# A change to a kernel

A Trainium2 kernel in raw Bass. Each change is traced through the code before it is run; then its result is given, and at the end why.

## The inputs

From the reference program:

~~~python
D_MODEL = 2048
BATCH = 1
SEQ = 256
DEPTH = 1
PLE_DIM = 256
A_HEADS = 16
A_KV_GROUPS = 4
A_REP = A_HEADS // A_KV_GROUPS
HEAD_DIM = 64
A_WIDTH = A_HEADS * HEAD_DIM
A_KV_WIDTH = A_KV_GROUPS * HEAD_DIM
CMP_LEN = 32
CMP_STRIDE = 16
CMP_RATIO = CMP_LEN // CMP_STRIDE
SEL_BLOCK = 64
SEL_TOP_N = 16
WINDOW = 512
Q_BLOCK = 128
FORCE_BONUS = 1000.0
B_WIDTH = D_MODEL // 2
B_GROUPS = 8
B_GROUP_DIM = B_WIDTH // B_GROUPS
B_CHUNK = 128
N_BRANCHES = 2
NEG = -1e30
EPS = 1e-6
IN_SPLITS = [A_WIDTH,
             6 * A_KV_WIDTH,
             3 * A_HEADS,
             A_WIDTH,
             2 * B_WIDTH,
             B_WIDTH,
             N_BRANCHES * D_MODEL]
IN_WIDTH = int(sum(IN_SPLITS))
SPLIT_IDX = [int(c) for c in np.cumsum(IN_SPLITS)[:-1]]
DEPTH_2 = 2
N_META = 16
GRID_W = 64
EPS_2 = 1e-5
N_EVEN = (DEPTH_2 + 1) // 2
N_ODD = DEPTH_2 // 2
SSD_HEAD_DIM = 64
SSD_WIDTH = D_MODEL
SSD_HEADS = SSD_WIDTH // SSD_HEAD_DIM
SSD_GROUPS = 8
SSD_STATE = 128
def setup_inputs(seed=0):
    out = dict(first_inputs(seed))
    for name, value in second_inputs(seed + 1).items():
        if name != "x":
            out[name + "_2"] = value
    return out
def setup_inputs(seed=0):
    import zlib
    import numpy as np
    out = dict(_drawn_inputs(seed))
    spreads = {}
    factors = {'cmp_pe_k': 8.0,
     'cmp_w1_k': 3.673,
     'cmp_w2_k': 3.627,
     'cmp_pe_v': 5.703,
     'ln_v_g': 7.526,
     'ln_v_b': 8.0,
     'sgu_b': 4.974,
     'e_norm_g_2': 3.155,
     'e_conv_b_2': 3.18,
     'e_ssd_norm_g_2': 4.87,
     'e_dw_b_2': 7.323,
     'e_ln_g_2': 8.0,
     'e_ln_b_2': 8.0,
     'o_norm_g_2': 8.0,
     'o_rpb_2': 8.0,
     'final_norm_g_2': 22.166,
     'e_D_2': 37.911}
    for name, (base, spread) in spreads.items():
        noise = np.random.default_rng([zlib.crc32(name.encode()), seed]).standard_normal(out[name].shape)
        drawn = base * np.exp(spread * noise) if base else spread * noise
        out[name] = __import__('jax').numpy.asarray(drawn.astype(out[name].dtype))
    for name, factor in factors.items():
        out[name] = (out[name] * factor).astype(out[name].dtype)
    return out
~~~

## The kernel

This version passes the check below. Parts that the changes do not touch are left out, as marked.

~~~python
from contextlib import ExitStack
import concourse.bass as bass
from concourse import mybir
F = mybir.dt.float32
R = mybir.dt.float32r
ALU = mybir.AluOpType
ACT = mybir.ActivationFunctionType
AX = mybir.AxisListType
ds = bass.ds
P = 128
D = 2048
DT = D // P
S1 = 256
META = 16
T2 = S1 + META
HD = 64
NEG = -1e30
UNITS = 32
HEADS, GROUPS = 16, 4
CMP_LEN, CMP_STRIDE = 32, 16
NC = S1 // CMP_STRIDE - 1
AW = HEADS * HD
# ... lines 23 to 26 left out
SH, SG, SN = 32, 8, 128
K5, K31 = 5, 31
EPS2 = 1e-5
GRID = 64
KH, KWIN = 4, 16
# ... lines 32 to 42 left out
R_CW = R_DW + K31
# ... lines 44 to 88 left out
class Steps:
    def __init__(self, eng, sem):
        self.eng, self.sem, self.n = eng, sem, 0
    def do(self, ins):
        ins.then_inc(self.sem, 1)
        self.n += 1
    def sync(self, back=0):
        self.eng.wait_ge(self.sem, self.n - back)
def build(nc, A, out):
    with ExitStack() as ctx:
# ... lines 99 to 101 left out
        def S(name):
            if name not in sems:
                sems[name] = ctx.enter_context(nc.semaphore(name))
            return sems[name]
# ... lines 106 to 110 left out
        RES = sb("residual", [P, DT, T2])
        PC = sb("param_cols", [P, DT, NROW])
        ident = sb("ident", [P, P])
# ... lines 114 to 119 left out
        nslopes = sb("nslopes", [P, HEADS])
        gates = sb("gates", [P, 2, 3 * HEADS])
        small = sb("small", [P, 64])
        Dcol = sb("d_cols", [P, DT])
        AN = 20352
        arena = sb("arena", [P, AN])
        ps = ctx.enter_context(nc.psum_tensor("ps", [P, 8, 512], F))
        def ar(off, *dims):
            n = 1
            for d in dims:
                n *= d
            assert off + n <= AN, (off, dims)
            v = arena[:, off:off + n]
            if len(dims) == 1:
                return v
            names = "abcd"[:len(dims)]
            kw = {names[i]: dims[i] for i in range(len(dims))}
            return v.rearrange(f"p ({' '.join(names)}) -> p {' '.join(names)}", **kw)
        SQX = ar(16724, 2, 4, T2)
        xnat = ar(0, 2, D)
        PR = ar(11392, D)
# ... lines 141 to 151 stand in the diff
        KB = ar(18900, 2, NC, CMP_LEN)
        VCB = ar(14400, 2, 512)
        Pc = ar(15424, 2, HEADS, NC)
        PcT = ar(15904, 2, 2, P)
        BC = ar(16416, 2, HEADS, NC)
        MC = ar(16896, 2, HEADS, NC)
        KCD = ar(17376, GROUPS, NC)
        VCN = ar(17440, S1)
        hid = ar(17700, 2, NC)
        dcb = ar(18060, 2, NC)
        dc_i = ar(18100, 2 * NC)
# ... lines 163 to 166 left out
        ZA = ar(13440, 8, S1)
# ... lines 168 to 183 left out
        GU = ar(0, DT, T2)
# ... lines 185 to 188 left out
        ROWS = ar(q, 2, 2, 2, T2)
        TRI = ar(q, 2, 3, T2)
        q += 2176
        SEG = ar(q, 2, 1088)
# ... lines 193 to 215 left out
        SO = ar(q + 12 * T2, 2, 2, T2)
# ... lines 217 to 219 left out
        MW = ar(q + 768, GRID)
# ... lines 221 to 247 left out
        hi_ready, half_done = S("hi_ready"), S("half_done")
        lo_sem = {"dve": S("lo_dve"), "pool": S("lo_pool")}
        acc_free = S("acc_free")
# ... lines 251 to 272 left out
        def load_stream(sp_eng, name, between=None):
# ... lines 274 to 276 left out
            for i in range(s.chunks):
                r = row + 8 * (i % per)
                at = col + 256 * (i // per)
# ... lines 280 to 282 left out
        def split_hi(act, c, n):
# ... lines 284 to 290 left out
            nc.scalar.activation(half_view(whi[c % 2], c, n), half_view(raw[c % RING], c, n), ACT.Copy).then_inc(hi_ready, 1)
# ... lines 292 to 365 left out
        def split_op_act(act, name, src, hi, per, free_at=0, only=None):
# ... lines 367 to 369 left out
            for g in range(n) if only is None else [only]:
                act.wait_ge(src_ready, g0 + g + 1)
                nc.scalar.activation(hi(g), src(g), ACT.Copy).then_inc(mh_ready, 1)
# ... lines 373 to 399 left out
        def norm_dve(dve, v, name, NT, eps, bank=4, width=D):
            e = NORM[name]
            for g in range(4):
                dve.wait_ge(norm_sq, 4 * e + g + 1)
                nc.vector.tensor_tensor(SQX[:, g % 2, 0:2, 0:NT], SQX[:, g % 2, 0:2, 0:NT], SQX[:, g % 2, 2:4, 0:NT],
                                        ALU.add).then_inc(norm_half, 1)
            dve.wait_ge(norm_sqfree, 4 * e + 4)
            nc.vector.tensor_scalar(ms[:, 0:NT], ps[:, bank, 0:NT], 1.0 / width, eps, ALU.mult,
                                    ALU.add).then_inc(norm_ms, 1)
# ... lines 409 to 411 left out
        def apply_dve(dve, v, name, src, row, NT, off=0, dst=None):
            g0, _ = SPL[name]
            at = (lambda g: SQX[:, g % 2, :, 0:NT]) if dst is None else dst
            for g in range(5):
                if g < 4:
                    if g >= 2 and dst is None:
                        dve.wait_ge(ml_ready, g0 + g - 1)
                    for t in range(4):
                        ins = nc.vector.scalar_tensor_tensor(
                            out=at(g)[:, t, :], in0=src(g)[:, t, :], scalar=PC[:, 4 * g + t, row:row + 1],
                            in1=rstd[:, 0:NT], op0=ALU.mult, op1=ALU.mult)
                    ins.then_inc(src_ready, 1)
# ... lines 424 to 427 left out
        def _(sp_eng):
# ... lines 429 to 474 left out
            def load_bias(H):
                e = H % 6
                sp_eng.wait_ge(S("bias_used"), max(0, 2 * (H // 2) - 4) + SEED)
# ... lines 478 to 488 left out
            for i in range(s.chunks):
                r, at = 8 * (i % 2), 256 * (i // 4) + (D if i % 4 < 2 else 0)
# ... lines 491 to 501 left out
        def _(pool):
# ... lines 503 to 516 left out
            for h in range(HEADS):
                sl = 2.0 ** (-8.0 * (h + 1) / HEADS)
                nc.gpsimd.memset(slopes[:, h:h + 1], sl)
                ins = nc.gpsimd.memset(nslopes[:, h:h + 1], -sl)
            ins.then_inc(S("slopes_ready"), 1)
# ... lines 522 to 533 left out
            pool.wait_ge(ml_ready, sum(SPL["h1"]))
            dci = dc_i.bitcast(mybir.dt.int32).rearrange("p (a n) -> p a n", a=2)
            g.do(nc.gpsimd.iota(dci, pattern=[[P, 2], [-CMP_STRIDE, NC]], base=-(CMP_LEN - 1), channel_multiplier=1))
            dmi = DMi.bitcast(mybir.dt.int32)
            g.do(nc.gpsimd.iota(dmi[:, 0:P], pattern=[[-1, P]], base=0, channel_multiplier=1))
            g.do(nc.gpsimd.iota(dmi[:, P:384], pattern=[[-1, S1]], base=P, channel_multiplier=1))
            g.do(nc.gpsimd.memset(MC, 1.0))
            g.do(nc.gpsimd.memset(VCB, 0.0))
            g.sync()
            g.do(nc.gpsimd.tensor_copy(dcb, dci))
            g.do(nc.gpsimd.affine_select(out=MC, in_=MC, compare_op=ALU.is_ge, fill=0.0, base=-(CMP_LEN - 1),
                                         pattern=[[P, 2], [0, HEADS], [-CMP_STRIDE, NC]], channel_multiplier=1))
            g.do(nc.gpsimd.tensor_copy(DM, dmi))
            g.sync()
            big = -NEG * 256.0
            g.do(nc.gpsimd.affine_select(out=DM[:, 0:P], in_=DM[:, 0:P], compare_op=ALU.is_ge, fill=big, base=0,
                                         pattern=[[-1, P]], channel_multiplier=1))
            g.do(nc.gpsimd.affine_select(out=DM[:, P:384], in_=DM[:, P:384], compare_op=ALU.is_ge, fill=big, base=P,
                                         pattern=[[-1, S1]], channel_multiplier=1))
            g.do(nc.gpsimd.tensor_tensor(
                BC, dcb.unsqueeze(2).to_broadcast([P, 2, HEADS, NC]),
                nslopes[:, :].unsqueeze(1).unsqueeze(3).to_broadcast([P, 2, HEADS, NC]), ALU.mult))
            g.sync()
            g.do(nc.gpsimd.affine_select(out=BC, in_=BC, compare_op=ALU.is_ge, fill=NEG, base=-(CMP_LEN - 1),
                                         pattern=[[P, 2], [0, HEADS], [-CMP_STRIDE, NC]], channel_multiplier=1))
            g.sync()
            pool.sem_inc(S("masks_ready"), 1)
            side("qb")
            side("kvs")
            one("gate")
            side("kvw")
            for n in ("zuz", "merge"):
                side(n)
            one("ple", 2)
# ... lines 568 to 586 left out
            for H in range(SH):
                e = H % 6
                pool.wait_ge(S(f"bias_landed_{e}"), 32 * (H // 6) + 32)
                for qt in range(2):
                    b = BIAS[:, e, qt, META:T2].rearrange("p (j c) -> p j c", j=KH)
                    ins = nc.gpsimd.tensor_tensor(b, b, MW.unsqueeze(1).to_broadcast([P, KH, GRID]), ALU.add)
                ins.then_inc(S("bias_ready"), 1)
            side("o3")
        @block.scalar
        def _(act):
# ... lines 597 to 615 left out
            for half in range(2):
                src = bass.AP(A["e_D_2"].tensor, half, [[0, HD], [2, DT]])
                nc.scalar.dma_start(Dcol[HD * half:HD * (half + 1), :], src, allow_slow_non_contiguous=True).then_inc(S("d_landed"), 16)
            halves(act, "act", 0)
            halves(act, "act", 1)
            def load_w1(j):
                act.wait_ge(S("w1_zeroed"), j + 1)
                nm = "kv"[j]
                for half in range(2):
# ... lines 625 to 627 left out
                    nc.scalar.dma_start(W2[j][o, HD * half:HD * (half + 1)], A[f"cmp_w2_{nm}"][0]).then_inc(S(f"w1_landed_{nm}"), 16)
                    nc.scalar.dma_start(peT[o, j, :], A[f"cmp_pe_{nm}"][0].rearrange("l d -> d l"),
                                        allow_slow_non_contiguous=True).then_inc(S(f"w1_landed_{nm}"), 16)
            def silu_hidden(j):
                act.wait_ge(S("hid_summed"), j + 1)
# ... lines 633 to 641 left out
            side("kvc", copy_to(qkvT[:, 8:12], ACT.Copy, S1))
            side("qa", copy_to(qkvT[:, 0:4], ACT.Copy, S1, scale=HD ** -0.5))
            silu_hidden(0)
            side("qb", copy_to(qkvT[:, 4:8], ACT.Copy, S1, scale=HD ** -0.5))
            silu_hidden(1)
            side("kvs", copy_to(qkvT[:, 12:16], ACT.Copy, S1))
            one("gate")
            act.wait_ge(half_done, 2 * ST["gate"].end)
            nc.scalar.activation(gates[:, :, :], ps[:, 2 * (ST["gate"].p0 % 2), 0:96].rearrange("p (a n) -> p a n", a=2),
                                 ACT.Sigmoid).then_inc(acc_free, 1)
            act.wait_ge(S("masks_ready"), 1)
            act.wait_ge(S("vcn_ready"), 1)
            for h in range(HEADS):
                r = NC * (h % 8)
                nc.scalar.dma_start(VCB[r:r + NC, h // 8, (h % 8) * HD:(h % 8 + 1) * HD],
                                    VCN[0:NC, (h // 4) * HD:(h // 4 + 1) * HD]).then_inc(S("vcb_landed"), 16)
            act.wait_ge(S("cmp_shifted"), 1)
            nc.scalar.activation(Pc, Pc, ACT.Exp).then_inc(S("cmp_exp"), 1)
            def kvw_extra(i):
                if i == 2:
                    act.wait_ge(S("pct_psum"), 1)
# ... lines 663 to 672 stand in the diff
                dst = ZA[:, t:t + 2] if t < 8 else UV[:, t - 8:t - 6] if t < 24 else ZB[:, t - 24:t - 22]
# ... lines 674 to 687 stand in the diff
                if U % 2 == 1:
                    zuz_to(U // 2)
                if U == 0:
                    attn_exp(0)
                if U + 1 < UNITS:
                    attn_exp(U + 1)
# ... lines 694 to 700 stand in the diff
                .then_inc(S("sgb_landed"), 16)
            act.wait_ge(acc_free, ST["merge"].p0)
            mg = ST["merge"]
            for m in range(mg.chunks):
# ... lines 705 to 708 left out
                if m % 2 == 1:
# ... lines 710 to 712 left out
                    nc.scalar.activation(dst, ps[:, pairof((mg.p0 + j) % 2), 0:S1],
                                         ACT.Copy if j < 8 else ACT.Sigmoid).then_inc(acc_free, 1)
# ... lines 715 to 718 left out
                if m == 2:
                    nc.scalar.activation(ZA, ZA, ACT.Silu).then_inc(S("za_silu"), 1)
# ... lines 721 to 724 left out
                if m == 5:
                    act.wait_ge(S("v_ms"), 1)
# ... lines 727 to 730 left out
                if m == 9:
                    for i in range(4):
                        act.wait_ge(S("vn_psum"), i + 1)
                        nc.scalar.activation(VN[:, i // 2, 4 * (i % 2):4 * (i % 2) + 4, :],
                                             ps[:, 4 + i, :].rearrange("p (a n) -> p a n", a=4), ACT.Copy).then_inc(S("vn_ready"), 1)
# ... lines 736 to 740 left out
            for i in range(2):
                for j in range(4 * i, 4 * i + 4):
                    act.wait_ge(S("ple_psum"), j + 1)
                    nc.scalar.activation(PLEb[:, 2 * j:2 * j + 2, :], ps[:, pairof((s.p0 + j) % 2), 0:S1], ACT.Copy).then_inc(acc_free, 1)
# ... lines 745 to 780 left out
            nc.scalar.activation(sp[1], sp[1], ACT.Exp, scale=-1.0).then_inc(S("sp_exp"), 1)
            nc.scalar.activation(alog, alog, ACT.Exp).then_inc(S("sp_exp"), 1)
# ... lines 783 to 795 left out
            def zb2_to(G):
                def evac(par):
                    dst = ZB2.rearrange("p (h i) n -> p i h n", h=2)[:, ds(G + 0, 1)].rearrange("p a h n -> p (a h) n")
                    nc.scalar.activation(dst, ps[:, pairof(par), 0:T2], ACT.Copy).then_inc(acc_free, 1)
                return evac
            for it in range(SG // 2):
                for gg in range(2):
# ... lines 803 to 805 left out
                    nc.scalar.activation(XST, XS[:, ds(G * 2 + 0, 2), :], ACT.Copy).then_inc(S("staged"), 1)
# ... lines 807 to 811 left out
                    for h in range(4):
                        act.wait_ge(S("seg_ready"), G * 4 + (h + 1))
                        nc.scalar.activation(SEG[:, h % 2, 0:800], SEG[:, h % 2, 0:800], ACT.Exp)
                        nc.scalar.activation(SEG[0:META, h % 2, 800:1088], SEG[0:META, h % 2, 800:1088], ACT.Exp).then_inc(S("seg_exp"), 1)
# ... lines 816 to 836 left out
            def cf_steps(i):
# ... lines 838 to 845 left out
                if 8 <= i < 12:
                    act.wait_ge(S("cf_scaled"), i - 7)
                    for t in range(4 * i - 32, 4 * i - 28):
                        ins = nc.scalar.activation(GU[:, t, :], GU[:, t, :], ACT.Silu, bias=PC[:, t, R_LNB:R_LNB + 1])
                    ins.then_inc(S("cf_silu"), 1)
# ... lines 851 to 861 left out
            def vo_copies(tq):
                for kt in range(3):
# ... lines 864 to 866 left out
                    nc.scalar.activation(VO[0:n, kt, 512 * tq:512 * tq + 512], ps[0:n, 4 + i % 4, :],
                                         ACT.Copy).then_inc(S("vo_ready"), 1)
            side("v", copy_to(KT, ACT.Copy, T2), extra=lambda i: vo_copies(i // 4 - 1) if i in (4, 8, 12) else None)
            kq, z3 = ST["kq"], ST["z3"]
            def odd_evac(j):
                if j < kq.pairs:
                    pair_wait(act, kq, j)
                    par = (kq.p0 + j) % 2
                    if j % 2 == 0:
                        nc.scalar.activation(tiles(KT, j // 2), ps[:, pairof(par), 0:T2], ACT.Copy).then_inc(acc_free, 1)
                    else:
                        nc.scalar.activation(tiles(QO, j // 2), ps[:, pairof(par), 0:S1], ACT.Copy, scale=HD ** -0.5).then_inc(acc_free, 1)
                else:
                    j -= kq.pairs
                    pair_wait(act, z3, j)
                    nc.scalar.activation(tiles(KT[:, :, 0:S1], j), ps[:, pairof((z3.p0 + j) % 2), 0:S1],
                                         ACT.Copy if j < 3 else ACT.Silu).then_inc(acc_free, 1)
            def soft_exp(U):
                b = U % 2
                act.wait_ge(S("n_negmax"), U + 1)
                for e in range(2):
                    ins = nc.scalar.activation(SO[:, b, e, :], SO[:, b, e, :], ACT.Exp, bias=small[:, 16 + 2 * b + e:17 + 2 * b + e],
                                               accum_out=small[:, 20 + 2 * b + e:21 + 2 * b + e])
                ins.then_inc(S("n_exp"), 1)
            def pt_copies(U):
# ... lines 892 to 894 left out
                nc.scalar.activation(PT2[0:META], ps[0:META, 7, 0:S1].rearrange("p (e n) -> p e n", e=2), ACT.Copy).then_inc(S("n_pt"), 1)
# ... lines 896 to 926 left out
        def _(dve):
# ... lines 928 to 954 left out
            def blocks(j):
                dve.wait_ge(S(f"w1_landed_{'kv'[j]}"), 96)
                if j:
                    dve.wait_ge(S("hid_summed"), 1)
                for half in range(2):
                    src = qkvT[:, 8 + 2 * j + half, :]
                    win = bass.AP(src.tensor, src.offset, [src.ap[0], [CMP_STRIDE, NC], [1, CMP_LEN]])
                    ins = V.tensor_tensor(KB[:, half], win, peT[:, j:j + 1, :].to_broadcast([P, NC, CMP_LEN]), ALU.add)
                ins.then_inc(S("kb_ready"), 1)
# ... lines 964 to 970 left out
            for gg in range(GROUPS):
                o = HD * (gg % 2)
                for half in range(2):
                    ins = V.tensor_scalar(KCD[HD * half:HD * (half + 1), gg, :],
                                          ps[o:o + HD, 5, NC * (gg // 2):NC * (gg // 2 + 1)], 1.0, None, ALU.mult)
            ins.then_inc(S("kcd_ready"), 1)
# ... lines 977 to 979 left out
            V.tensor_copy(VCN[0:NC, :], ps[0:NC, 5, 256:512]).then_inc(S("vcn_ready"), 1)
            dve.wait_ge(S("sc_psum"), 2)
            dve.wait_ge(S("masks_ready"), 1)
# ... lines 983 to 991 left out
            V.tensor_tensor(Pc3, Pc3, cmx.unsqueeze(2).to_broadcast([P, 32, NC]), ALU.subtract).then_inc(S("cmp_shifted"), 1)
            def swap_halves(br, t):
                src = qkvT[:, 12 + 4 * br + t, :]
                V.tensor_copy(KX[0:HD, 2 * br + t, :], src[HD:P])
                V.tensor_copy(KX[HD:P, 2 * br + t, :], src[0:HD]).then_inc(S("kx_ready"), 1)
            kw = ST["kvw"]
            for i in range(kw.chunks):
                halves(dve, "dve", kw.c0 + i + 2)
                if i == 0:
# ... lines 1001 to 1007 left out
                    v.do(V.tensor_tensor(cco.rearrange("p (a h) -> p a h", a=2), cz.rearrange("p (a h) -> p a h", a=2),
                                         gates[:, :, 0:HEADS], ALU.mult))
                    v.sync()
                    V.tensor_tensor(Pc3, Pc3, cco.unsqueeze(2).to_broadcast([P, 32, NC]), ALU.mult).then_inc(S("pc_norm"), 1)
# ... lines 1012 to 1014 left out
            dve.wait_ge(acc_free, ST["zuz"].p0)
            swap_halves(1, 0)
            for br in range(2):
                dve.wait_ge(S("vn1_psum"), br + 1)
# ... lines 1019 to 1058 stand in the diff
                if m == 1:
                    for i in range(2):
                        dve.wait_ge(S("wst_psum"), i + 1)
                        V.tensor_tensor(WST[:, 4 * i:4 * i + 4, :], ps[:, 6 + i, :].rearrange("p (a n) -> p a n", a=4),
                                        triF[:, :].unsqueeze(1).to_broadcast([P, 4, P]), ALU.mult).then_inc(S("wst_ready"), 1)
                if m == 2:
# ... lines 1065 to 1067 left out
                    V.tensor_tensor(Vv, Vv, ms[:, 0:S1].unsqueeze(1).to_broadcast([P, 8, S1]), ALU.subtract).then_inc(S("v_centred"), 1)
                if m == 4:
                    dve.wait_ge(S("v_var"), 1)
                    V.tensor_scalar(ms[:, 0:S1], ps[:, 5, 0:S1], 1.0 / BW, EPS1, ALU.mult, ALU.add).then_inc(S("v_ms"), 1)
                if m == 5:
                    dve.wait_ge(S("v_rt"), 1)
                    v.do(V.reciprocal(rstd[:, 0:S1], rstd[:, 0:S1]))
                if m == 6:
                    v.sync()
                    for t in range(8):
                        v.do(V.scalar_tensor_tensor(out=Vv[:, t, :], in0=Vv[:, t, :], scalar=PC[:, t, R_LNV:R_LNV + 1],
# ... lines 1079 to 1088 stand in the diff
                        V.tensor_scalar(Vv[:, t, :], Vv[:, t, :], PC[:, 8 + t, R_LNV:R_LNV + 1], None, ALU.add).then_inc(S("v_normed"), 1)
                if m in (11, 12):
                    dve.wait_ge(S("sgb_landed"), 16)
                    dve.wait_ge(S("u_gelu"), 1)
                    dve.wait_ge(S("zb_silu"), 1)
                    for i in (0, 1) if m == 11 else (2, 3):
# ... lines 1095 to 1097 left out
                        for k in range(2):
                            t = 2 * i + k
                            v.do(V.tensor_tensor(SGB2[:, k].rearrange("p (c n) -> p c n", c=2), sv[:, k],
                                                 SGB[:, t, :].unsqueeze(1).to_broadcast([P, 2, P]), ALU.add))
                        v.do(V.tensor_tensor(UV[:, 2 * i:2 * i + 2, :], UV[:, 2 * i:2 * i + 2, :], ZB[:, 2 * i:2 * i + 2, :], ALU.mult))
                        v.sync()
                        v.do(V.tensor_tensor(ZB[:, 2 * i:2 * i + 2, :], UV[:, 2 * i:2 * i + 2, :], SGB2, ALU.mult))
                    if m == 12:
                        v.sync()
                        dve.sem_inc(S("ob_ready"), 1)
                if m == 18:
# ... lines 1109 to 1114 stand in the diff
                split_op_dve(dve, "oa1", op(ZA, S1, 2), op(MH, S1, 2), op(ML, S1, 2), gq)
            def up_a(j, par):
                g_ = GA[:, tl(j), :]
                V.tensor_tensor(g_, g_, ps[:, pairof(par), 0:S1], ALU.mult).then_inc(acc_free, 1)
            def up_b(j, par):
# ... lines 1120 to 1123 left out
                v.do(V.tensor_tensor(ga, ga, gb, ALU.add))
# ... lines 1125 to 1138 left out
            def add_res(NT, off=0, name=None):
                def evac(j, par):
                    r = RES[:, tl(j), off:off + NT]
                    ins = V.tensor_tensor(r, r, ps[:, pairof(par), 0:NT], ALU.add).then_inc(acc_free, 1)
# ... lines 1143 to 1167 left out
            for t in range(DT):
                ins = V.scalar_tensor_tensor(out=RES[:, t, META:T2], in0=RES[:, t, META:T2], scalar=PC[:, t, R_FINAL:R_FINAL + 1],
                                             in1=rstd[:, 0:S1], op0=ALU.mult, op1=ALU.mult)
                if t % 4 == 3:
                    ins.then_inc(S("block2_in"), 1)
# ... lines 1173 to 1268 left out
            def conv5(name, half):
                def evac(j, par):
# ... lines 1271 to 1276 left out
                    for tap in (0, 1, 3, 4):
                        d = tap - 2
                        lo, hi = max(0, -d), T2 - max(0, d)
                        for k in range(2):
                            last = tap == 4 and k == 1
                            v.sync(0 if last else 1)
                            ins = V.scalar_tensor_tensor(out=o[k][:, lo:hi], in0=x[k][:, lo + d:hi + d], scalar=col(k, R_CW + 2 * tap + half),
                                                         in1=o[k][:, lo:hi], op0=ALU.mult, op1=ALU.add)
                            if last:
                                ins.then_inc(acc_free, 1)
# ... lines 1287 to 1301 left out
            def seg(G, h):
# ... lines 1303 to 1305 left out
                for i, (d, st, lo, hi, at) in enumerate(SSD_COLS):
                    n = P if st < 2 else META
                    ins = V.tensor_scalar(SEG[0:n, b, at:at + hi - lo], ROWS[0:n, hp, d, h % 2, lo:hi],
                                          cN[0:n, st, ds(G * 4 + (SH * d + h), 1)], 0.0, ALU.subtract, ALU.min)
                ins.then_inc(S("seg_ready"), 1)
            def weigh(G, h, cols=SSD_COLS):
# ... lines 1312 to 1315 left out
                for i, (d, st, lo, hi, at) in enumerate(cols):
                    n = P if st < 2 else META
                    sg = SEG[0:n, b, at:at + hi - lo]
                    ins = V.scalar_tensor_tensor(out=sg, in0=sg, scalar=dtN[0:n, st, ds(G * 4 + (SH * d + h), 1)],
                                                 in1=CBM[0:n, at:at + hi - lo], op0=ALU.mult, op1=ALU.mult)
                if cols[-1] == SSD_COLS[-1]:
                    ins.then_inc(S("w_ready"), 1)
            def y_tile(G, k):
# ... lines 1324 to 1326 left out
                V.scalar_tensor_tensor(out=xt, in0=xt, scalar=Dcol[:, t], in1=ps[:, 4 + k, 0:T2],
                                       op0=ALU.mult, op1=ALU.add).then_inc(S("y_used"), 1)
# ... lines 1329 to 1368 left out
            def cf_half(g):
                dve.wait_ge(norm_sq, 4 * cf + g + 1)
                V.tensor_tensor(SQX[:, g % 2, 0:2, :], SQX[:, g % 2, 0:2, :], SQX[:, g % 2, 2:4, :],
                                ALU.add).then_inc(norm_half, 1)
            def cf_steps(i):
# ... lines 1374 to 1377 left out
                if i in (1, 2):
                    for gq in (2 * i - 2, 2 * i - 1):
                        gu = op(GU, T2)(gq)
                        V.tensor_tensor(gu, gu, ms[:, :].unsqueeze(1).to_broadcast([P, 4, T2]), ALU.subtract).then_inc(S("cf_centred"), 1)
# ... lines 1382 to 1387 left out
                if i == 5:
                    dve.wait_ge(norm_sqfree, 4 * cf + 4)
                    V.tensor_scalar(ms[:, :], ps[:, 4, 0:T2], 1.0 / D, EPS2, ALU.mult, ALU.add).then_inc(norm_ms, 1)
# ... lines 1391 to 1394 left out
                if 7 <= i < 11:
                    for t in range(4 * i - 28, 4 * i - 24):
                        ins = V.scalar_tensor_tensor(out=GU[:, t, :], in0=GU[:, t, :], scalar=PC[:, t, R_LNG:R_LNG + 1], in1=rstd[:, :],
                                                     op0=ALU.mult, op1=ALU.mult)
                    ins.then_inc(S("cf_scaled"), 1)
# ... lines 1400 to 1419 left out
            def soft(U):
# ... lines 1421 to 1425 left out
                V.tensor_tensor(SO[:, b], BIAS[:, p:p + 2, qt, :], ps[:, 4:6, 0:T2], ALU.add).then_inc(S("bias_used"), 1)
                dve.wait_ge(S("bias_used"), U + (1 + SEED))
                V.tensor_reduce(small[:, 16 + 2 * b:18 + 2 * b], SO[:, b], AX.X, ALU.max, negate=True).then_inc(S("n_negmax"), 1)
            def normalise(U):
# ... lines 1430 to 1433 left out
                for e in range(2):
                    ins = V.tensor_scalar(SO[:, b, e, :], SO[:, b, e, :], small[:, 24 + 2 * b + e:25 + 2 * b + e], None, ALU.mult)
                ins.then_inc(S("n_norm"), 1)
# ... lines 1437 to 1483 left out
        def _(pe):
            T = nc.tensor
# ... lines 1486 to 1504 left out
            def hidden(j):
# ... lines 1506 to 1509 left out
                mm.then_inc(S("hid_summed"), 1)
# ... lines 1511 to 1515 left out
            T.matmul(ps[:, 5, 0:2 * NC], W2[0], hid.rearrange("p a n -> p (a n)"), start=True, stop=True).then_inc(S("kc_psum"), 1)
# ... lines 1517 to 1523 left out
            for qb in range(2):
                for h in range(HEADS):
                    o = HD * (h % 2)
                    at = (HEADS // 2 * qb + h // 2) * NC
                    mm = T.matmul(ps[:, 6 if h % 2 else 7, at:at + NC],
                                  qkvT[o:o + HD, h // 2, P * qb:P * qb + P], KCD[o:o + HD, h // 4, :], start=True, stop=True)
                    if qb == 1 and h >= HEADS - 2:
                        mm.then_inc(S("sc_psum"), 1)
            natural(pe, "gate", [(0, P), (P, P)], 3 * HEADS)
            stream_pe(pe, "kvw", hi=3)
            pe.wait_ge(S("pc_norm"), 1)
            for half in range(2):
                for qb in range(2):
                    mm = T.transpose(ps[0:120, 6, (2 * half + qb) * P:(2 * half + qb + 1) * P],
                                     Pc[:, qb, 8 * half:8 * half + 8, :].rearrange("p h n -> p (h n)"), ident[:, :])
            mm.then_inc(S("pct_psum"), 1)
# ... lines 1540 to 1552 stand in the diff
                    for j in range(2):
                        mm = T.transpose(ps[:, 4 + br, 256 * tt + P * j:256 * tt + P * j + P],
                                         qkvT[:, 14 + 4 * br + j, P * tt:P * tt + P], ident[:, :])
                mm.then_inc(S("vn1_psum"), 1)
            multiply(pe, zu, 0, 1, S1)
# ... lines 1558 to 1604 stand in the diff
                            mm = T.transpose(ps[:, 6 + i, P * k:P * k + P], WS[:, 4 * i + k, :], ident[:, :])
                        mm.then_inc(S("wst_psum"), 1)
                if m == 2:
                    pe.wait_ge(S("v_gelu"), 1)
                    for t in range(8):
                        mm = T.matmul(ps[:, 4, 0:S1], ones[:, :], Vv[:, t, :], start=(t == 0), stop=(t == 7))
                    mm.then_inc(S("v_sum"), 1)
                if m == 4:
                    pe.wait_ge(S("v_sq"), 1)
# ... lines 1614 to 1631 stand in the diff
                        mm.then_inc(S("vn_psum"), 1)
                if m == 11:
                    pe.wait_ge(S("vn_ready"), 4)
                    for i in range(4):
                        for k in range(2):
                            for c in range(2):
                                mm = T.matmul(ps[:, 4 + i, 256 * k + P * c:256 * k + P * c + P], VN[:, c, 2 * i + k, :], WST[:, 2 * i + k, :],
# ... lines 1639 to 1727 left out
            for i in range(ST["oa"].chunks):
                stream_pe(pe, "oa", NT=T2, need="ya", lo=i, hi=i + 1)
                if i == 0:
                    pe.wait_ge(S("conv31_done"), 1)
                    T.matmul(ps[:, 5, 0:T2], ones[:, :], CSUM[:, :], start=True, stop=True).then_inc(S("cf_sum"), 1)
# ... lines 1733 to 1774 left out
            def n_sums(U):
                G, qt = U // 2, U % 2
                pe.wait_ge(S("n_pt"), U + (1 + SEED))
                for kt in range(3):
                    n = P if kt < 2 else META
                    for e in range(2):
                        o, H = HD * e, 2 * G + e
# ... lines 1782 to 1831 left out
~~~

## The check

Each version is built for the chip and then run in the instruction-level simulator with its race detector on. The run must end, and the outputs must be finite and agree with the reference within bounds. A version can fail by a data race, a semaphore race, a deadlock, NaN or inf, wrong values, a read of memory that it has not written, or a refusal by the build. The simulator fills memory that was never written with NaN and refuses most reads of bytes that still belong to an earlier tile.

## Change 1, to the kernel above

~~~diff
--- before.py
+++ after.py
@@ -141,11 +141,10 @@
         qkvT = ar(0, 20, S1)
         Vn = ar(5120, 2, 2, S1)
         KX = ar(6144, 4, S1)
-        SCb = ar(9856, 2, 384)
-        Eb = ar(10624, 2, 384)
-        PTb = ar(2048, 2, 384)
+        SOb = ar(9856, 2, 2, S1)
+        PTb = ar(2048, 2, 512)
         DM = ar(19860, 384)
-        ON = ar(11392, 2, AW)
+        OA = ar(11392, 8, S1)
         W1 = [ar(6144, CMP_LEN, P), ar(10240, CMP_LEN, P)]
         W2 = [ar(5120, P), ar(5248, P)]
         peT = ar(5376, 2, CMP_LEN)
@@ -663,10 +662,6 @@
                     nc.scalar.activation(PcT[0:120], ps[0:120, 6, :].rearrange("p (a b n) -> p a b n", a=2, b=2),
                                          ACT.Copy).then_inc(S("pct_ready"), 1)
             side("kvw", copy_to(qkvT[:, 16:20], ACT.Copy, S1), extra=kvw_extra)
-            for i in range(4):
-                act.wait_ge(S("oc_psum"), i + 1)
-                nc.scalar.activation(ON[:, i // 2, 512 * (i % 2):512 * (i % 2) + 512], ps[:, 4 + i, :],
-                                     ACT.Copy).then_inc(S("oc_ready"), 1)
             zu = ST["zuz"]
             def zuz_to(j):
                 t = 2 * j
@@ -674,14 +669,12 @@
                 pair_wait(act, zu, j)
                 nc.scalar.activation(dst, ps[:, pairof((zu.p0 + j) % 2), 0:S1], ACT.Copy).then_inc(acc_free, 1)
             def attn_exp(U):
-                b = U % 2
+                b, n = U % 2, P * (U % 4 // 2 + 1)
                 act.wait_ge(S("a_negmax"), U + 1)
-                if U >= 2:
-                    act.wait_ge(S("a_ptpsum"), U - 1)
-                nc.scalar.activation(Eb[:, b, 0:P], SCb[:, b, 0:P], ACT.Exp, bias=small[:, 2 * b:2 * b + 1],
-                                     accum_out=small[:, 8 + 2 * b:9 + 2 * b])
-                nc.scalar.activation(Eb[:, b, P:384], SCb[:, b, P:384], ACT.Exp, bias=small[:, 2 * b + 1:2 * b + 2],
-                                     accum_out=small[:, 9 + 2 * b:10 + 2 * b]).then_inc(S("a_exp"), 1)
+                for h in range(2):
+                    ins = nc.scalar.activation(SOb[:, b, h, 0:n], SOb[:, b, h, 0:n], ACT.Exp, bias=small[:, 2 * b + h:2 * b + h + 1],
+                                               accum_out=small[:, 8 + 2 * b + h:9 + 2 * b + h])
+                ins.then_inc(S("a_exp"), 1)
             split_hi(act, zu.c0 + 2, 0)
             for U in range(UNITS):
                 split_hi(act, zu.c0 + U + 2, 1)
@@ -694,7 +687,8 @@
                 act.wait_ge(S("a_ptpsum"), U + 1)
                 if U >= 2:
                     act.wait_ge(S("a_pv"), U - 1)
-                nc.scalar.activation(PTb[:, U % 2, :], ps[:, 6, 0:384], ACT.Copy).then_inc(S("a_pt"), 1)
+                m = S1 * (U % 4 // 2 + 1)
+                nc.scalar.activation(PTb[:, U % 2, 0:m], ps[:, 6, 0:m], ACT.Copy).then_inc(S("a_pt"), 1)
                 split_hi(act, zu.c0 + U + 3, 0)
             nc.scalar.dma_start(WS, A["sgu_w"][0].rearrange("g t s -> t g s")).then_inc(S("ws_landed"), 16)
             nc.scalar.dma_start(SGB, bass.AP(A["sgu_b"].tensor, 0, [[0, P], [1, BG * P]]).rearrange("p (g t) -> p g t", g=BG)) \
@@ -1019,40 +1013,43 @@
                 V.tensor_copy(Vn[:, br], ps[:, 4 + br, :].rearrange("p (a n) -> p a n", a=2)).then_inc(S("vn1_copied"), 1)
             swap_halves(1, 1)
             def attn_soft(U):
-                b, h = U % 2, 4 * (U // 8) + U % 8 // 2
+                b, n, at = U % 2, P * (U % 4 // 2 + 1), P * (U % 4 // 2)
                 dve.wait_ge(S("a_scores"), U + 1)
                 if U >= 2:
-                    dve.wait_ge(S("a_exp"), U - 1)
-                V.scalar_tensor_tensor(out=SCb[:, b, :], in0=DM, scalar=nslopes[:, h:h + 1], in1=ps[:, 4 + b, 0:384],
-                                       op0=ALU.mult, op1=ALU.add).then_inc(S("a_biased"), 1)
+                    dve.wait_ge(S("a_ptpsum"), U - 1)
+                for h in range(2):
+                    H = 2 * (U // 4) + h
+                    ins = V.scalar_tensor_tensor(out=SOb[:, b, h, 0:n], in0=DM[:, at:at + n], scalar=nslopes[:, H:H + 1],
+                                                 in1=ps[:, 4 + h, 0:n], op0=ALU.mult, op1=ALU.add)
+                ins.then_inc(S("a_biased"), 1)
                 dve.wait_ge(S("a_biased"), U + 1)
-                V.tensor_reduce(small[:, 2 * b:2 * b + 1], SCb[:, b, 0:P], AX.X, ALU.max, negate=True)
-                V.tensor_reduce(small[:, 2 * b + 1:2 * b + 2], SCb[:, b, P:384], AX.X, ALU.max, negate=True).then_inc(S("a_negmax"), 1)
-            def attn_acc(U):
-                b, h = U % 2, 4 * (U // 8) + U % 8 // 2
+                V.tensor_reduce(small[:, 2 * b:2 * b + 2], SOb[:, b, :, 0:n], AX.X, ALU.max, negate=True).then_inc(S("a_negmax"), 1)
+            def attn_norm(U):
+                b, qb, branch = U % 2, U % 4 // 2, U % 2
+                n = P * (qb + 1)
                 dve.wait_ge(S("a_exp"), U + 1)
                 v.do(V.reciprocal(small[:, 12 + 2 * b:14 + 2 * b], small[:, 8 + 2 * b:10 + 2 * b]))
                 v.sync()
-                g = HEADS * (1 + b) + h
-                v.do(V.tensor_tensor(small[:, 12 + 2 * b:14 + 2 * b].unsqueeze(2), small[:, 12 + 2 * b:14 + 2 * b].unsqueeze(2),
-                                     gates[:, :, g:g + 1], ALU.mult))
-                v.sync()
+                for h in range(2):
+                    g = HEADS * (1 + branch) + 2 * (U // 4) + h
+                    ins = V.tensor_scalar(SOb[:, b, h, 0:n], SOb[:, b, h, 0:n], small[:, 12 + 2 * b + h:13 + 2 * b + h],
+                                          gates[:, qb, g:g + 1], ALU.mult, ALU.mult)
+                ins.then_inc(S("a_norm"), 1)
+            def attn_take(U):
+                i, qb = U // 4, U % 4 // 2
                 dve.wait_ge(S("a_pv"), U + 1)
-                if U == 0:
-                    dve.wait_ge(S("oc_ready"), 4)
-                if U >= 1:
-                    dve.wait_ge(S("a_acc"), U)
-                for qb in range(2):
-                    o = ON[:, qb, HD * h:HD * h + HD]
-                    ins = V.scalar_tensor_tensor(out=o, in0=ps[:, 7, HD * qb:HD * qb + HD],
-                                                 scalar=small[:, 12 + 2 * b + qb:13 + 2 * b + qb], in1=o, op0=ALU.mult, op1=ALU.add)
-                ins.then_inc(S("a_acc"), 1)
+                at = P * (U % 4 // 2)
+                V.tensor_copy(OA[:, i, P * qb:P * qb + P], ps[:, 7, at:at + P]).then_inc(S("a_acc"), 1)
             attn_soft(0)
+            attn_norm(0)
             for U in range(UNITS):
                 if U + 1 < UNITS:
                     attn_soft(U + 1)
                 halves(dve, "dve", ST["zuz"].c0 + U + 2)
-                attn_acc(U)
+                if U + 1 < UNITS:
+                    attn_norm(U + 1)
+                if U % 2 == 1:
+                    attn_take(U)
             mg = ST["merge"]
             for m in range(mg.chunks):
                 halves(dve, "dve", mg.c0 + m + 2)
@@ -1079,10 +1076,8 @@
                                                     in1=rstd[:, 0:S1], op0=ALU.mult, op1=ALU.mult))
                 if m == 7:
                     dve.wait_ge(S("za_silu"), 1)
-                    for i in range(4):
-                        dve.wait_ge(S("oT_psum"), i + 1)
-                        V.tensor_tensor(ZA[:, 2 * i:2 * i + 2, :], ZA[:, 2 * i:2 * i + 2, :],
-                                        ps[:, 4 + i, :].rearrange("p (a n) -> p a n", a=2), ALU.mult).then_inc(S("oT_used"), 1)
+                    dve.wait_ge(S("a_acc"), UNITS // 2)
+                    V.tensor_tensor(ZA, ZA, OA, ALU.mult).then_inc(S("oa_gated"), 1)
                 if m == 8:
                     v.sync()
                     for t in range(8):
@@ -1109,6 +1104,7 @@
                     dve.wait_ge(S("pT_psum"), 1)
                     V.tensor_copy(pT, ps[:, 4, :].rearrange("p (a n) -> p a n", a=2)).then_inc(src_ready, 1)
                     dve.wait_ge(src_ready, SPL["p"][0] + 1)
+                    dve.wait_ge(S("oa_gated"), 1)
                     dve.sem_inc(src_ready, 8)
             split_op_dve(dve, "p", lambda gg: pT, lambda gg: PH, lambda gg: PL, 0)
             for gq in range(4):
@@ -1540,13 +1536,9 @@
             stream_pe(pe, "kvw", lo=3)
             pe.wait_ge(S("pct_ready"), 1)
             pe.wait_ge(S("vcb_landed"), 16 * HEADS)
-            for qb in range(2):
-                for half in range(2):
-                    T.matmul(ps[:, 4 + 2 * qb + half, :], PcT[0:120, half, qb, :], VCB[0:120, half, :], start=True,
-                             stop=True).then_inc(S("oc_psum"), 1)
             zu, mg = ST["zuz"], ST["merge"]
             multiply(pe, zu, 0, 0, S1)
-            pe.wait_ge(S("oc_ready"), 2)
+            pe.wait_ge(S("vcn_ready"), 1)
             pe.wait_ge(acc_free, zu.p0)
             for br in range(2):
                 for tt in range(2):
@@ -1558,47 +1550,58 @@
             for n in ("y_psum", "n_scores", "n_pv", "n_ptpsum", "n_pt", "y_used"):
                 pe.sem_inc(S(n), SEED)
             def a_scores(U):
-                G, h, b = U // 8, 4 * (U // 8) + U % 8 // 2, U % 2
-                o = HD * (h % 2)
-                kt = qkvT[o:o + HD, 12 + 4 * b + G // 2, :] if G % 2 == h % 2 else KX[o:o + HD, 2 * b + G // 2, :]
-                pe.wait_ge(S("kx_ready"), (2, 3, 4)[(G // 2) + b if G // 2 == 0 else 2])
-                if U < 2:
-                    pe.wait_ge(S("vn1_copied"), b + 1)
+                i, qb, branch = U // 4, U % 4 // 2, U % 2
+                G, n = i // 2, P * (qb + 1)
+                pe.wait_ge(S("kx_ready"), 2 if branch == 0 else 3 + G // 2)
+                if U == 0:
+                    pe.wait_ge(S("vn1_copied"), 2)
                 else:
-                    pe.wait_ge(S("a_biased"), U - 1)
-                for qb in range(2):
-                    n = P * (qb + 1)
-                    mm = T.matmul(ps[:, 4 + b, P * qb:P * qb + n], qkvT[o:o + HD, h // 2, P * qb:P * qb + P],
-                                  kt[:, 0:n], start=True, stop=True)
+                    pe.wait_ge(S("a_biased"), U)
+                for h in range(2):
+                    o = HD * h
+                    kt = qkvT[o:o + HD, 12 + 4 * branch + G // 2, :] if G % 2 == h else KX[o:o + HD, 2 * branch + G // 2, :]
+                    mm = T.matmul(ps[:, 4 + h, 0:n], qkvT[o:o + HD, i, P * qb:P * qb + P], kt[:, 0:n], start=True, stop=True)
                 mm.then_inc(S("a_scores"), 1)
+            def a_sums(U):
+                i, qb, branch = U // 4, U % 4 // 2, U % 2
+                G, at = i // 2, P * qb
+                pe.wait_ge(S("a_pt"), U + 1)
+                pe.wait_ge(S("a_acc"), U // 2)
+                if branch == 0:
+                    if U == 0:
+                        pe.wait_ge(S("pct_ready"), 1)
+                        pe.wait_ge(S("vcb_landed"), 16 * HEADS)
+                    T.matmul(ps[:, 7, at:at + P], VCB[0:120, i // 4, P * (i % 4):P * (i % 4) + P], PcT[0:120, i // 4, qb, :],
+                             start=True, stop=False)
+                for k in range(qb + 1):
+                    for h in range(2):
+                        o = HD * h
+                        mm = T.matmul(ps[o:o + HD, 7, at:at + P], Vn[:, branch, k, HD * G:HD * G + HD],
+                                      PTb[:, U % 2, P * (h * (qb + 1) + k):P * (h * (qb + 1) + k) + P],
+                                      start=False, stop=(branch == 1 and k == qb))
+                mm.then_inc(S("a_pv"), 1)
             a_scores(0)
             for U in range(UNITS):
-                b, G = U % 2, U // 8
+                b, blocks = U % 2, U % 4 // 2 + 1
                 if U + 1 < UNITS:
                     a_scores(U + 1)
                 nxt, at = (zu, U + 1) if U + 1 < zu.chunks else (mg, 0)
                 multiply(pe, nxt, at, 0, S1)
-                pe.wait_ge(S("a_exp"), U + 1)
+                pe.wait_ge(S("a_norm"), U + 1)
                 if U >= 1:
                     pe.wait_ge(S("a_pt"), U)
                 else:
-                    pe.wait_ge(S("oc_ready"), 4)
-                for k in range(3):
-                    mm = T.transpose(ps[:, 6, P * k:P * k + P], Eb[:, b, P * k:P * k + P], ident[:, :])
+                    pe.wait_ge(S("pct_ready"), 1)
+                for h in range(2):
+                    for k in range(blocks):
+                        mm = T.transpose(ps[:, 6, P * (blocks * h + k):P * (blocks * h + k) + P], SOb[:, b, h, P * k:P * k + P], ident[:, :])
                 mm.then_inc(S("a_ptpsum"), 1)
                 multiply(pe, nxt, at, 1, S1)
-                pe.wait_ge(S("a_pt"), U + 1)
-                if U >= 1:
-                    pe.wait_ge(S("a_acc"), U)
-                for o, blocks in ((0, [(0, 0)]), (HD, [(1, 0), (2, 1)])):
-                    for k, (blk, tt) in enumerate(blocks):
-                        mm = T.matmul(ps[:, 7, o:o + HD], PTb[:, b, P * blk:P * blk + P], Vn[:, b, tt, HD * G:HD * G + HD],
-                                      start=(k == 0), stop=(k == len(blocks) - 1))
-                mm.then_inc(S("a_pv"), 1)
+                a_sums(U)
             for m in range(1, mg.chunks):
                 stream_pe(pe, "merge", lo=m, hi=m + 1)
                 if m == 1:
-                    pe.wait_ge(S("a_acc"), UNITS)
+                    pe.wait_ge(S("a_acc"), UNITS // 2)
                     pe.wait_ge(S("ws_landed"), 16)
                     for i in range(2):
                         for k in range(4):
@@ -1614,18 +1617,9 @@
                     for t in range(8):
                         mm = T.matmul(ps[:, 5, 0:S1], ones[:, :], SQv[:, t, :], start=(t == 0), stop=(t == 7))
                     mm.then_inc(S("v_var"), 1)
-                if m == 6:
-                    pe.wait_ge(S("v_ms"), 1)
-                    pe.wait_ge(S("wst_ready"), 2)
-                    for i in range(4):
-                        for k in range(2):
-                            for qb in range(2):
-                                mm = T.transpose(ps[:, 4 + i, 256 * k + P * qb:256 * k + P * qb + P],
-                                                 ON[:, qb, (2 * i + k) * P:(2 * i + k + 1) * P], ident[:, :])
-                        mm.then_inc(S("oT_psum"), 1)
                 if m == 9:
                     pe.wait_ge(S("v_normed"), 8)
-                    pe.wait_ge(S("oT_used"), 4)
+                    pe.wait_ge(S("wst_ready"), 2)
                     for i in range(4):
                         for k in range(4):
                             mm = T.transpose(ps[:, 4 + i, P * k:P * k + P], Vv[:, 4 * (i % 2) + k, P * (i // 2):P * (i // 2) + P], ident[:, :])
~~~

### Trace

1. The diff in order.
   - Views: `SCb`/`Eb` become `SOb` (9856, 1024 words), `PTb` grows to 2x512 at 2048, and `ON` becomes `OA` (11392, 8x256).
   - ACT: the four `oc_psum` evacuations go. `attn_exp` works per head on `SOb`. The `PTb` copy has length 256 or 512.
   - DVE: `attn_soft` biases two heads from banks 4 and 5. `attn_norm` scales by reciprocal and gate and raises `a_norm`. `attn_take` copies bank 7 into `OA` on odd U. At m == 7 one product forms `ZA*OA` and raises `oa_gated`, with a wait for it added before the `src_ready` increment.
   - PE: the compressed-branch matmuls `PcT` x `VCB` leave the place after `kvw` and enter `a_sums`. Scores, transposes and sums are re-indexed. The `oT_psum` block goes, and m == 9 waits `wst_ready`.

2. Indices. U = 4i + 2qb + branch. U=0: i 0, qb 0, n=128, `DM[:, 0:128]`. U=2: n=256, `DM[:, 128:384]`, the causal columns built for the second query block. U=31: i=7, qb 1, branch 1, heads 14 and 15, G=3. `nslopes[:, H:H+1]` with H=2i+h runs to 15, and g = 16(1+branch)+H reaches 47 of 48. These fit.

3. Does `PTb` overrun live data? It ends at 3072, where `qkvT` tile 12 starts (12*256 = 3072). Tiles 8 to 11 are the compressed K/V inputs of `blocks`, used before the attention loop. U odd with qb 1 fills 512 words of slot 1, 2560 to 3072, exactly. `SOb` ends at 10880, inside the old extent. `OA` ends at 13440, where `ZA` starts. These ranges close.

4. Is the bank 7 accumulation sound? At U=0 the `VCB` matmul with `start=True` covers 128 partitions and columns 0:128. The head matmuls with `start=False` add on rows 0:64 and 64:128. U=1 adds again, and `attn_take(1)` copies. U=2 starts in columns 128:256 and clears the bits of the whole bank in those quadrants, which the Trainium skill's PSUM page describes. Group qb 0 is finished by then, and `pe.wait_ge(S("a_acc"), U // 2)` gives 1, so the copy is done. At U=4 it asks 2, given by take(3). Only one group is open at a time.

5. Slots and scores banks. `a_scores(U)` waits `a_biased >= U`, so unit U-1 has left banks 4 and 5. `attn_soft(2)` waits `a_ptpsum >= 1`, so the transposes of `SOb[:, 0]` for unit 0 are over. Bank 6 transposes of U wait `a_pt >= U`. `PTb` slot reuse waits `a_pv >= U-1`: at U=2 that is 1, a_sums(0) complete. These close.

6. Could the loop deadlock? DVE before the loop needs `a_scores` 1 and `a_exp` 1; PE's `a_scores(0)` and ACT's `attn_exp(0)` at U=0 supply them. DVE trip 1 does soft(2), norm(2), then take(1), which needs `a_pv` 2. ACT at U=1 issues exp(2) before waiting `a_ptpsum` 2, and PE reaches a_sums(1) after `a_norm` 2, made in DVE trip 0. The last trip skips soft and norm, and take(31) needs `a_pv` 32. The total of `a_acc` is 16 = UNITS//2. No cycle appears.

7. Operands. `tensor_scalar` takes two [P,1] pointer scalars from `small` and `gates`; `gates` is already an elementwise partner of `small` data. The reduce gives [P,2] from [P,2,n], the form that `soft` uses. The second operand read in `a_sums`, `VCB[0:120, i//4, P*(i%4):...]`, matches the DMA placement `VCB[r:r+NC, h//8, (h%8)*HD...]` for heads 2i and 2i+1. Its rows match `PcT`. The arithmetic is right provided `VCB` and `PcT` still hold their data.

8. Does `VCB` live long enough? `VCB = ar(14400, 2, 512)` spans 14400 to 15424. `ZA = ar(13440, 8, S1)` spans 13440 to 15488. Hence `VCB` lies almost wholly under `ZA` tiles 3 to 7. `PcT` at 15904 lies outside.

9. Who writes `ZA`, and when? `dst = ZA[:, t:t + 2] if t < 8` in `zuz_to(j)`, with t=2j, called on odd U with j=U//2.
   - U=1: 13440 to 13952, clear of `VCB`.
   - U=3: 13952 to 14464, covers `VCB` 14400 to 14464.
   - U=5: 14464 to 14976, the rest of half 0 and the start of half 1.
   - U=7: 14976 to 15488, the rest of half 1.

   In the old code all `VCB` reads finished before `oc_psum` reached 4, which ACT awaited before its zuz loop. That removed ACT wait was the ordering.

10. Is the U=3 write ordered against `a_sums(2)`? `a_sums(2)` reads half 0, columns 0:128, words 14400 to 14528. It stands on PE after `multiply(nxt, at, 1, S1)` with at=3. ACT trip 2 waits `a_ptpsum >= 3` and `a_pv >= 1`, copies `PTb`, then in trip 3 runs `pair_wait(act, zu, 1)` and writes. The pair is chunks 2 and 3, whose last half is issued before `a_sums(2)`; the body of `pair_wait` is left out, and its use is to await those chunks. `a_pv >= 3` is not awaited by ACT until trip 4. PE's `a_sums(2)` waits `a_pt >= 3`, already raised. Thus nothing shown orders the read of 14400 to 14464 against the ACT write.

11. The same pair returns at U=4/5: `a_sums(4)` reads 14528 to 14656 while `zuz_to(2)` writes 14464 to 14976, with `a_pv >= 5` awaited only in trip 6. The skill's overview page calls unsynchronised access by two engines to one memory a hazard.

12. Apart from timing, `a_sums(6)` waits `a_pt >= 7`, which ACT raises after `zuz_to(2)`. It therefore reads gate projections where V values belong. Every even unit from 8 to 30 reads overwritten `VCB` too. The numbers are finite but wrong, and the zero off-diagonal blocks are gone.

13. The tail: `oa_gated` follows `a_acc` 16 and `za_silu`, and `wst_ready` 2 is kept for banks 6 and 7 at m == 9. These close.

14. Weighing: the first fault met is the unordered ACT write of `ZA[:, 2:4]` against PE's read of `VCB` in unit 2, repeated in units 4/5. The wrong values are certain on every schedule, but they would show only at the output comparison, after the race detector has seen the earlier pair. The forecast is a data race, with wrong values behind it.

Verdict before the run: it fails with a data race (chance of passing: 3 in 100).

### Result

The version failed with a data race.

~~~text
RaceCondition: Single-core race (core 0)
WRITE(arena) without proper synchronization with prior op READ(arena) which is PE instruction #1437, but this WRITE is only synchronized with PE instructions through #1436.
Prior Instruction I-10563 :  PE Matmult wait:S[a_acc]>=1 out=[dt.float32@ps_set+3712:[[4096, 128], [1, 128]]] in=[dt.float32@arena_set+16032:[[20352, 120], [1, 128]], dt.float32@arena_set+14400:[[20352, 120], [1, 128]]] start_tensor_calc=True stop_tensor_calc=False tile_size=(128, 128) tile_position=(0, 0) 
Current Instruction I-1576 : ACT Activation wait:S[half_done]>=50 out=[dt.float32@arena_set+13952:[[20352, 128], [1, 512]]] in=[dt.float32@ps_set:[[4096, 128], [512, 2], [1, 256]], 0, 1, 0] func=ActivationFunctionType.Copy  update:S[acc_free]++1
~~~

## Trying a fix

Step 10 found it: I-1576 is the ACT write of `ZA[:, 2:4]` at 13952, 512 words; the prior PE Matmult, waiting `a_acc>=1`, is unit 2's read of `VCB` at 14400 with `PcT` at 16032. Every `VCB` read must precede `zuz_to`, since step 12 rules out delaying one copy.

~~~diff
--- before.py
+++ after.py
@@ -663,4 +663,8 @@
                                          ACT.Copy).then_inc(S("pct_ready"), 1)
             side("kvw", copy_to(qkvT[:, 16:20], ACT.Copy, S1), extra=kvw_extra)
+            for i in range(4):
+                act.wait_ge(S("oc_psum"), i + 1)
+                nc.scalar.activation(OA[:, 2 * i:2 * i + 2, :], ps[:, 4 + i, :].rearrange("p (a n) -> p a n", a=2),
+                                     ACT.Copy).then_inc(S("oc_ready"), 1)
             zu = ST["zuz"]
             def zuz_to(j):
@@ -1040,5 +1044,8 @@
                 dve.wait_ge(S("a_pv"), U + 1)
                 at = P * (U % 4 // 2)
-                V.tensor_copy(OA[:, i, P * qb:P * qb + P], ps[:, 7, at:at + P]).then_inc(S("a_acc"), 1)
+                if U == 1:
+                    dve.wait_ge(S("oc_ready"), 4)
+                o = OA[:, i, P * qb:P * qb + P]
+                V.tensor_tensor(o, o, ps[:, 7, at:at + P], ALU.add).then_inc(S("a_acc"), 1)
             attn_soft(0)
             attn_norm(0)
@@ -1537,7 +1544,14 @@
             pe.wait_ge(S("pct_ready"), 1)
             pe.wait_ge(S("vcb_landed"), 16 * HEADS)
+            for i in range(HEADS // 2):
+                for qb in range(2):
+                    at = S1 * (i % 2) + P * qb
+                    mm = T.matmul(ps[:, 4 + i // 2, at:at + P], VCB[0:120, i // 4, P * (i % 4):P * (i % 4) + P],
+                                  PcT[0:120, i // 4, qb, :], start=True, stop=True)
+                if i % 2 == 1:
+                    mm.then_inc(S("oc_psum"), 1)
             zu, mg = ST["zuz"], ST["merge"]
             multiply(pe, zu, 0, 0, S1)
-            pe.wait_ge(S("vcn_ready"), 1)
+            pe.wait_ge(S("oc_ready"), 2)
             pe.wait_ge(acc_free, zu.p0)
             for br in range(2):
@@ -1568,10 +1582,4 @@
                 pe.wait_ge(S("a_pt"), U + 1)
                 pe.wait_ge(S("a_acc"), U // 2)
-                if branch == 0:
-                    if U == 0:
-                        pe.wait_ge(S("pct_ready"), 1)
-                        pe.wait_ge(S("vcb_landed"), 16 * HEADS)
-                    T.matmul(ps[:, 7, at:at + P], VCB[0:120, i // 4, P * (i % 4):P * (i % 4) + P], PcT[0:120, i // 4, qb, :],
-                             start=True, stop=False)
                 for k in range(qb + 1):
                     for h in range(2):
@@ -1579,5 +1587,5 @@
                         mm = T.matmul(ps[o:o + HD, 7, at:at + P], Vn[:, branch, k, HD * G:HD * G + HD],
                                       PTb[:, U % 2, P * (h * (qb + 1) + k):P * (h * (qb + 1) + k) + P],
-                                      start=False, stop=(branch == 1 and k == qb))
+                                      start=(branch == 0 and k == 0), stop=(branch == 1 and k == qb))
                 mm.then_inc(S("a_pv"), 1)
             a_scores(0)
@@ -1592,5 +1600,5 @@
                     pe.wait_ge(S("a_pt"), U)
                 else:
-                    pe.wait_ge(S("pct_ready"), 1)
+                    pe.wait_ge(S("oc_ready"), 4)
                 for h in range(2):
                     for k in range(blocks):
~~~

ACT now awaits `oc_psum` 4 before any `ZA` write, so every read of `VCB` and `PcT` is over. The compressed sums enter `OA` already transposed, and `attn_take` adds both attention branches. Each head opens its own quadrants of bank 7, so neither start clears the other head's bits. The banks 4 to 7 are free again through `oc_ready`. The remaining risk is a fault of the rewritten attention that the race hid, such as an ordering resting on left-out lines. Chance of passing: 84 in 100.

The patched version passed the check.

The run confirms the ordering and the values in the simulator; the patched version was not run on a chip. The patch cures the fault: ACT starts its `ZA` writes only after `oc_psum` 4. It gives up adding the compressed branch inside bank 7 and brings back four evacuations before the loop. "Every `VCB` read must precede `zuz_to`" is too strong: a `VCB` and a `PcT` both placed outside the words written during the loop would also do.

## Why change 1 failed

A write that reuses a buffer's words must be ordered after the last read of their old contents; the race detector's message reports a write that is not. In the kernel before the change every `VCB` matmul raised `oc_psum`, and ACT waited for all four before its zuz loop. The change deleted that wait and moved the reads into `a_sums`.

By the code a chip would be harmed too (not run): `a_sums(6)` waits `a_pt` 7, raised after `zuz_to(2)` has overwritten its values.

The trace in hindsight. The forecast was right, and step 10 decided it. Step 8 is false in "almost wholly under `ZA`": 14400 to 15424 lies entirely inside 13440 to 15488. It also cleared `PcT` against `ZA` only; the places of `UV` and `ZB` are left out, and in the patched version the `PcT` reads end before any of them is written by the zuz loop. Step 10 rested on the unprinted `pair_wait`, which the `half_done` wait in the message bears out. Step 12's overwriting holds by the code, though no run reached it. The patched version's pass settles, for the simulator, the doubts on slots, deadlock and the operands it kept in steps 5 to 7. It does not test step 4's opening of bank 7 by the `VCB` matmul, since each head now opens its own rows.

To carry over. When reads of a scratch buffer move later, or an engine's wait on them is deleted, list every view overlapping that buffer's words and check what now orders each writer of those views after the moved reads.
